# A change to a kernel

A Trainium2 kernel in raw Bass. Each change is traced through the code before it is run; then its result is given, and at the end why.

## The inputs

From the reference program:

~~~python
D_MODEL = 1024
BATCH = 1
SEQ = 512
DEPTH = 1
N_META = 16
ATT_HEADS = 4
ATT_HEAD_DIM = 64
ATT_V_DIM = 2 * ATT_HEAD_DIM
REC_HEADS = 4
REC_DK = 128
REC_DV = 128
ATT_WIDTH = ATT_HEADS * ATT_V_DIM
REC_WIDTH = REC_HEADS * REC_DV
MIX_WIDTH = ATT_WIDTH + REC_WIDTH
COL_SIZES = (
    ATT_HEADS * 2 * ATT_HEAD_DIM,
    ATT_HEADS * 2 * ATT_HEAD_DIM,
    ATT_WIDTH,
    REC_HEADS * REC_DK,
    REC_HEADS * REC_DK,
    REC_WIDTH,
    REC_WIDTH,
)
IN_COLS = sum(COL_SIZES)
SPLIT_POINTS = tuple(int(v) for v in np.cumsum(COL_SIZES)[:-1])
Q_BLOCK = 128
REC_CHUNK = 64
ROPE_THETA = 10000.0
PEER_HEADS = 8
PEER_QUERY_DIM = 256
N_KEYS = 128
N_EXPERTS = N_KEYS * N_KEYS
PEER_TOPK = 16
PEER_BLOCK = 128
EPS = 1e-6
DEPTH_2 = 4
N_MIXERS = 3
EXPAND = 2
D_INNER = EXPAND * D_MODEL
POOL_WINDOWS = (2, 4, 8, 16)
N_POOL_GROUPS = len(POOL_WINDOWS)
POOL_GROUP = D_INNER // N_POOL_GROUPS
CONV_WIDTH = 3
N_HEADS = 16
QK_NOPE_DIM = 128
QK_ROPE_DIM = 64
Q_LORA_RANK = 384
def setup_inputs(seed=0):
    out = dict(first_inputs(seed))
    for name, value in second_inputs(seed + 1).items():
        if name != "x":
            out[name + "_2"] = value
    return out
def setup_inputs(seed=0):
    import zlib
    import numpy as np
    out = dict(_drawn_inputs(seed))
    spreads = {}
    factors = {'diff_lambda_k2': 4.173,
     'pool_norm_2': 2.777,
     'pool_scale_2': 3.941,
     'conv_norm_2': 2.79,
     'mla_norm_2': 8.0,
     'mla_q_norm_2': 8.0,
     'mla_kv_norm_2': 8.0,
     'final_norm_2': 2.795}
    for name, (base, spread) in spreads.items():
        noise = np.random.default_rng([zlib.crc32(name.encode()), seed]).standard_normal(out[name].shape)
        drawn = base * np.exp(spread * noise) if base else spread * noise
        out[name] = __import__('jax').numpy.asarray(drawn.astype(out[name].dtype))
    for name, factor in factors.items():
        out[name] = (out[name] * factor).astype(out[name].dtype)
    return out
~~~

## The kernel

This version passes the check below. Parts that the changes do not touch are left out, as marked.

~~~python
import math
from contextlib import ExitStack
import numpy as np
import concourse.bass as bass
from concourse import mybir
F32 = mybir.dt.float32
F32R = mybir.dt.float32r
BF16 = mybir.dt.bfloat16
PARTS = 3
BATCH = 8
I32 = mybir.dt.int32
U32 = mybir.dt.uint32
# ... lines 13 to 15 left out
P = 128
D = 1024
KD = D // P
T = 512
TT = T // P
M = 16
TM = T + M
# ... lines 23 to 25 left out
HEADS = 4
# ... lines 27 to 36 left out
QL, KL = 3, 2
# ... lines 38 to 56 left out
SLAB_AT, N_FIRST = _starts(_FIRST, 0)
# ... lines 58 to 77 left out
TILE_AT, N_TILES = _starts(
    (("ak", 4), ("aq", 4), ("rf", 4), ("av", 5), ("rq", 4), ("ri", 5), ("rg", 4), ("wo", 8), ("wq", 16), ("sk", 16),
     ("hid", KEYS), ("pin0", 32), ("pgrp0", 16), ("pout0", 8), ("cin", 64), ("cout", 8),
     ("mlat", 6), ("mz", 16), ("mqr", 8), ("mhead", 48), ("mout", 8),
     ("pin1", 32), ("pgrp1", 16), ("pout1", 8)), 0)
# ... lines 83 to 85 left out
    tiles = [("q", 0), ("k", 0), ("q", 1), ("k", 1)] + [("v", t) for t in range(TT)]
# ... lines 87 to 99 left out
def _weight_places(tile):
# ... lines 101 to 103 left out
    first = (QL + KL) * i + (QL if x == "k" else 0)
# ... lines 105 to 168 left out
NORM_I = {name: i for i, (name, _) in enumerate(NORMS)}
NORM_K = dict(NORMS)
NORM_AT, _ = _starts(NORMS, 0)
# ... lines 172 to 182 left out
CONST_AT, N_CONST = _starts(
    (("ident", P), ("rot", P), ("causal", P), ("iota", P), ("invfreq", 1), ("sign", 1)), 0)
# ... lines 185 to 192 left out
        self.eng, self.sem, self.n, self.i, self.per = eng, sem, 0, None, 0
# ... lines 194 to 200 left out
        self.i, self.per, self.start = i, per, self.n
# ... lines 202 to 205 left out
def build(nc, a):
    with ExitStack() as ctx:
        psA = ctx.enter_context(nc.psum_tensor("ring_banks", [P, 4, 512], F32))
        psB = ctx.enter_context(nc.psum_tensor("work_banks", [P, 4, 512], F32))
        psBf = psB[:, :, :].rearrange("p b n -> p (b n)")
# ... lines 211 to 225 left out
        def sem(name):
            return ctx.enter_context(nc.semaphore(name))
# ... lines 228 to 236 left out
        ident16 = halved("ident16", "mask16", P)
        causal16 = halved("causal16", "mask16", P, at=P)
# ... lines 239 to 248 left out
        ident = const[:, 0:P]
# ... lines 250 to 267 left out
        ri = region("ri", TT + 1, T)
# ... lines 269 to 271 left out
        mixed = raw[:, 0:KD * T].rearrange("p (k t) -> p k t", k=KD)
        mixed_lo = rounded("mixed_lo", "raw", KD, T)
        pairT = mixed[:, HEADS:2 * HEADS, :]
# ... lines 275 to 282 left out
        kT = region("kT", HEADS, TM)
        qT = region("qT", HEADS, T)
# ... lines 285 to 287 left out
        av = region("av", TT + 1, T)
        probs = region("probs", 2, TM)
        lgm = over("levels", place["ropt"], GLA_LEVELS + 1, P)
        wgt = region("wgt", TM)
        wT = region("wT", TT + 1, P)
# ... lines 293 to 299 left out
        assert top[0] <= place["av"]
# ... lines 301 to 385 left out
        def raw_parts(name, *columns):
            parts = [nc.alloc_sbuf_tensor_at(f"raw_{name}{i}", [P, n, T], F32R, offset=base + 4 * column)[:]
                     for i, (column, n) in enumerate(columns)]
            def raw(k):
                out = []
                for half in range(2):
                    x, n = half * KD + k, 0
                    for part, (_, size) in zip(parts, columns):
# ... lines 394 to 398 left out
        mix_raw = (place["kT"] + 63) // 64 * 64
# ... lines 400 to 421 left out
        s_ones = sem("ones_set")
        whr = sem("slab_hi_ready")
        split = sem("slab_split")
        split_v_ = sem("slab_split_by_vector")
        xsc = sem("normed_scaled")
        xhi = sem("normed_hi_ready")
# ... lines 428 to 433 stand in the diff
        z_h = sem("gated_split")
        p_vh = sem("v_hi_ready")
        p_vs = sem("v_split")
        loaded = [sem(f"slab{r}_loaded") for r in range(RING)]
        done = sem("tile_computed")
# ... lines 439 to 462 left out
        a_t = sem("att_weights_transposed")
        a_c = sem("att_weights_copied")
        a_o = sem("att_out")
        a_oc = sem("att_out_copied")
# ... lines 467 to 526 left out
        s_out = sem("output_written")
        block = ctx.enter_context(nc.Block())
        def slab(s):
            return whi[s % RING], wlo[s % RING]
        def normed(name, k):
            if name in STREAMED and name != "fin2":
# ... lines 533 to 539 stand in the diff
            return s + 1 - 2 * (s > SLAB_AT["sk"])
        def slab_in(eng, s, i=None, per=RING):
            eng.wait_ge(split_v_ if s in VECTOR_SLABS else split, at(LOW_N[s], i, per))
        @block.sync
        def _(sp):
            def load_slab(src, s, j, i=None):
                if s >= RING:
                    step = 0 if i is None else FREED[s] - FREED[s - RING]
                    sp.wait_ge(done, at(FREED[s - RING], i, step))
                piece = src[j] if i is None else src[bass.ds(i * RING + j, 1)].rearrange("o p n -> p (o n)")
                sp.dma_start(slot[s % RING], piece.rearrange("p (k m) -> p k m", k=8)).then_inc(loaded[s % RING], 16)
            def layer(name, n, first=True):
# ... lines 552 to 554 left out
                for s in range(s0, s0 + min(n, RING) if first else s0):
# ... lines 556 to 558 left out
                if name == "mout":
                    for x in range(RING, n):
                        last, k = OUT_ORDER[8 * (x - RING) + 7]
                        if k == 15:
                            sp.wait_ge(done, TILE_AT["mout"] + last + 1)
# ... lines 564 to 585 left out
            for name, n in _FIRST[1:]:
                layer(name, n)
                if name == "aq":
                    sp.wait_ge(done, TILE_AT["ak"] + 4)
# ... lines 590 to 599 left out
            def next_u(u, i=None):
                s = U_AT + RING + u
                if u < KEYS - RING:
                    sp.wait_ge(done, at(FREED[s - RING], i, 4))
# ... lines 604 to 658 left out
            for name, n in _SECOND:
                layer(name, n, first=name != "pin0")
                if name == "mlat":
                    sp.wait_ge(done, TILE_AT["cout"] + 8)
# ... lines 663 to 668 left out
        def _(pool):
# ... lines 670 to 675 left out
            def split_slabs(s0, n):
                with pool.Fori(0, n // RING) as i:
                    for r in range(RING):
                        split_slab(s0 + r, i)
                for s in range(s0 + n // RING * RING, s0 + n):
                    split_slab(s)
            def split_v(b, gi):
                for r in range(4):
# ... lines 684 to 690 stand in the diff
            pool.wait_ge(g_x, 1)
            pool.tensor_tensor(kd, kd, kk, ALU.mult).then_inc(g_q, 1)
            pool.wait_ge(g_x, 3)
            pool.tensor_tensor(qd, qd, q_rec, ALU.mult).then_inc(g_q, 1)
            split_slabs(SLAB_AT["wo"], SLAB_AT["sk"] - SLAB_AT["wo"])
            split_slabs(U_AT, AHEAD * TT)
# ... lines 697 to 702 left out
            split_slabs(SLAB_AT["mlat"], SLAB_AT["pin1"] - SLAB_AT["mlat"])
# ... lines 704 to 706 left out
        def _(pe):
            def norm(name, meta=False):
                n, k0, kn = NORM_I[name], NORM_AT[name], NORM_K[name]
                if n:
                    pe.wait_ge(msr, NORM_I["fin1"] if name == "pool0" else n)
                if name in STREAMED:
                    pe.wait_ge(squ, k0 + kn)
# ... lines 714 to 717 left out
                for k in range(kn):
                    pe.wait_ge(sqr, k0 + k + 1)
                    if meta:
                        pe.matmul(psB[:, 2, 0:M], ones, sq[:, (k0 + k) % 2, T:TM], start=(k == 0), stop=(k == kn - 1))
                    pe.matmul(psB[:, 3, :], ones, sq[:, (k0 + k) % 2, 0:T],
                              start=(k == 0), stop=(k == kn - 1)).then_inc(squ, 1)
            def spread_tokens(name):
                pe.wait_ge(n_f, STREAMED.index(name) + 1)
                for x in range(2 if name == "pool0" else 1):
                    for c in range(TT):
                        factor = token_rstd[:, x, c:c + 1].to_broadcast([P, P])
                        mm = pe.matmul(psB[:, 2 - x, c * P:(c + 1) * P], factor, ident, start=True, stop=True)
                mm.then_inc(n_sp, 1)
            def sum_heads(first, bank):
                for h in range(HEADS):
                    pe.wait_ge(h_sq, first + h + 1)
# ... lines 734 to 737 left out
            def spread_factor(h, bank):
                for c in range(TT):
                    factor = head_factor[:, h, c:c + 1].to_broadcast([P, P])
                    mm = pe.matmul(psB[:, bank, c * P:(c + 1) * P], factor, ident, start=True, stop=True)
                mm.then_inc(h_sp, 1)
            def free_bank(t, i=None, per=0):
                if t >= RING:
                    pe.wait_ge(out_, at(t - RING + 1, i, per))
                return psA[:, t % RING, :]
# ... lines 747 to 756 left out
            def first_tiles(name):
                s0, t0 = SLAB_AT[FIRST_OF[name]], TILE_AT[FIRST_OF[name]]
                for r in range(RAW_TILES[name]):
# ... lines 760 to 763 left out
                    for k in range(8):
# ... lines 765 to 771 left out
                        if k == 7:
                            mm.then_inc(done, 1)
# ... lines 774 to 777 left out
            def in_halves(bank, r, w, first, second, size, k):
                for part, x in ((1, 0), (0, 1), (0, 0)):
                    start, stop = k == 0 and part == 1, k == 7 and part + x == 0
                    pe.matmul(psA[:, bank, 0:TH], w[part], first[x], start=start, stop=stop)
                    mm = pe.matmul(psB[:, r, 0:size], w[part], second[x], start=start, stop=stop)
                return mm
            def first_tiles_of_all():
                s0 = SLAB_AT["ak"]
# ... lines 786 to 788 left out
                for k in range(8):
# ... lines 790 to 795 left out
                    if k == 7:
                        mm.then_inc(done, 1)
# ... lines 798 to 802 left out
                for r in range(1, 4):
# ... lines 804 to 808 left out
                    mm.then_inc(done, 1)
            def project8(name, n, x=(xh, xlo), between=None, fresh=None, done_tiles=0):
                s0, t0 = SLAB_AT[name], TILE_AT[name]
                def tiles(r0, count, i, first=0):
                    for r in range(r0, r0 + count):
                        slab_in(pe, s0 + first + r, i)
                        free_bank(t0 + first + r, i, 4)
                    for k in range(8):
                        if fresh and r0 == max(done_tiles - 4, 0) and i is None:
                            pe.wait_ge(fresh[0], fresh[1] + k + 1)
                        for r in range(r0, r0 + count):
                            w = pick(slab(s0 + r), k)
                            mm = product(pe, psA[:, (t0 + r) % RING, :], w, pick(x, k, slice(0, T)), k == 0, k == 7)
                            if k == 7:
                                mm.then_inc(done, 1)
# ... lines 824 to 836 left out
                first = 4 if fresh or between else 0
                if n - first >= 4 and (fresh or n > 4):
                    with pe.Fori(0, (n - first) // 4) as i:
                        for r in range(4):
                            tiles(r, 1, i, first)
            def project_with_meta(name):
# ... lines 843 to 845 left out
                for r in range(4):
# ... lines 847 to 851 left out
                    mm.then_inc(done, 1)
            def project16(name, x, ready, base=0):
                s0, t0 = SLAB_AT[name], TILE_AT[name]
                with pe.Fori(0, 2) as i:
                    for r in range(4):
# ... lines 857 to 864 left out
                        mm.then_inc(done, 1)
            def tokens_first(name, meta_bank, between):
                s0, t0 = SLAB_AT[name], TILE_AT[name]
                for r in range(4):
                    between(r)
                    slab_in(pe, s0 + r)
                    for t in range(TT + 1):
                        if r == 0 and t < TT:
                            free_bank(t0 + t)
                        bank = psA[:, (t0 + t) % RING, :] if t < TT else psB[0:M, meta_bank, :]
# ... lines 875 to 878 left out
                    mm.then_inc(done, 1 if r < 3 else 2)
# ... lines 880 to 898 left out
            tokens_first("av", 3, rotate_some)
# ... lines 900 to 902 left out
            pe.wait_ge(out_, TILE_AT["av"] + TT + 1)
            def filler(name, r, k0, k1):
                s0, t = SLAB_AT[name], TILE_AT[name] + r
                if k0 == 0:
                    pe.wait_ge(out_, t)
                bank = psA[:, 0, :]
                if name == "ri":
                    for k in range(k0, k1):
# ... lines 911 to 917 left out
                else:
                    slab_in(pe, s0 + r)
                    for k in range(k0, k1):
                        mm = product(pe, bank, pick(slab(s0 + r), k), pick((xh, xlo), k, slice(0, T)), k == 0, k == 7)
                if k1 == 8:
                    mm.then_inc(done, 1)
            def scores(n):
                h, i = divmod(n, TT)
# ... lines 926 to 944 stand in the diff
                pe.wait_ge(a_w, n + 1)
                if n:
# ... lines 947 to 953 stand in the diff
                if i == 0 and h:
                    pe.wait_ge(a_oc, h)
# ... lines 956 to 962 stand in the diff
                for pair in range(2):
                    if lv:
                        pe.wait_ge(g_c, 2 * lv + pair - 1)
                    for h in (2 * pair, 2 * pair + 1):
                        for c in range(TT):
                            keys = lev[lv % 2][:, h, c * P:(c + 1) * P]
                            late = keys.rearrange("p (b t) -> p b t", t=2 * half)[:, :, half:2 * half]
                            x = (h % 2 * TT + c) * P // 2
                            mm = pe.matmul(psA[:, 1 + pair, x:x + P // 2], keys, late, start=True, stop=True)
                    mm.then_inc(g_a, 1)
            def diagonal(heads):
                for h in heads:
                    pe.wait_ge(g_c, 2 * GLA_LEVELS + h - 1)
                    for c in range(TT):
                        mm = pe.matmul(psA[:, 1 + h % 2, c * P:(c + 1) * P], kk[:, h, c * P:(c + 1) * P],
                                       q_rec[:, h, c * P:(c + 1) * P], start=True, stop=True)
                    mm.then_inc(g_a, 1)
            def turn_keys(h):
                if h >= 2:
                    pe.wait_ge(g_k, h - 1)
                for c in range(TT):
                    mm = pe.transpose(psA[:, 1 + h % 2, c * P:(c + 1) * P], kd[:, h, c * P:(c + 1) * P], ident)
                mm.then_inc(g_t, 1)
            scores(0)
            for n in range(HEADS * TT):
# ... lines 988 to 993 stand in the diff
                    diagonal((0, 1))
                turn(n)
                if n + 1 < HEADS * TT:
                    scores(n + 1)
                else:
                    turn_keys(2)
                    turn_keys(3)
# ... lines 1001 to 1007 stand in the diff
                    pe.wait_ge(g_c, G_COPIES)
# ... lines 1009 to 1014 stand in the diff
                for h in range(HEADS):
                    if n == 0:
                        left, right = kdT[0:M, h, TT, :], ri[0:M, TT, h * P:(h + 1) * P]
                    else:
                        left, right = kdT[:, h, n - 1, :], ri[:, n - 1, h * P:(h + 1) * P]
# ... lines 1020 to 1024 left out
            pe.wait_ge(a_oc, HEADS)
            pe.wait_ge(g_s, TT)
            pe.wait_ge(g_q, 2)
            for h in range(HEADS):
                for c in range(TT):
                    o = psA[:, h, c * P:(c + 1) * P]
                    pe.matmul(o, ri[:, c, h * P:(h + 1) * P], pairT[:, h, c * P:(c + 1) * P], start=True, stop=False)
# ... lines 1032 to 1034 left out
            def attention_half(k):
                pe.wait_ge(m_h, k + 1)
                for r in range(4):
                    product(pe, psA[:, (t0 + r) % RING, :], pick(slab(s0 + r), k), pick((xh, mixed_lo), k), k == 0, False)
# ... lines 1039 to 1057 left out
            for r in range(4):
                for k in range(HEADS, 8):
                    pe.wait_ge(m_h, k + 1)
                    mm = product(pe, psA[:, (t0 + r) % RING, :], pick(slab(s0 + r), k), pick((xh, mixed_lo), k), False, k == 7)
                mm.then_inc(done, 1)
            for r in range(4, 8):
# ... lines 1064 to 1067 left out
                mm.then_inc(done, 1)
# ... lines 1069 to 1074 left out
            for tt in range(TT):
                for b in range(4):
# ... lines 1077 to 1081 left out
                    mm.then_inc(done, 1)
            def ahead_tile(u, i=None, per=4):
# ... lines 1084 to 1088 left out
                mm.then_inc(done, 1)
            for tt in range(TT):
# ... lines 1091 to 1099 left out
                pe.transpose(b[:, 0:P], sel[:, 0, :], ident)
                pe.transpose(b[:, P:2 * P], sel[:, 1, :], ident)
                pe.transpose(b[:, 2 * P:3 * P], gates.rearrange("p h k -> p (h k)"), ident).then_inc(p_tp, 1)
# ... lines 1103 to 1122 left out
            def out_bank(d):
                return psA[:, d, :] if d < 4 else psB[:, d - 4, :]
            def spread(g, gi, first=False):
                b = g % 2
                for r in range(4):
                    pe.wait_ge(p_w, at(4 * g + r + 1, gi, 8))
                    pe.wait_ge(p_vs, at(4 * g + r + 1, gi, 8))
                    for d in range(KD):
                        mm = product(pe, out_bank(d), pick((vhi[b], vlo[b]), r, slice(d * P, (d + 1) * P)),
                                     (ghi[:, b, :, r, :], glo[:, b, r, :]), first and r == 0, False)
# ... lines 1133 to 1145 left out
            spread(0, None, first=True)
# ... lines 1147 to 1152 left out
            def pool_layer(j):
# ... lines 1154 to 1158 left out
                with pe.Fori(0, 2) as i:
                    for r in range(4):
                        slab_in(pe, s0 + r, i)
                        for half in range(2):
# ... lines 1163 to 1168 left out
                            mm.then_inc(done, 1)
# ... lines 1170 to 1187 left out
            for t in range(8):
# ... lines 1189 to 1194 left out
                mm.then_inc(done, 1)
                if t:
                    rotate_queries(t - 1)
            def head_tile(j):
                ln, (x, i) = (lat_hi, lat_lo), HEAD_TILES[j]
                bank = psA[:, j % 2, :]
# ... lines 1201 to 1211 left out
                mm.then_inc(done, 1)
            def mla_scores(s):
                p, n = divmod(s, TT)
                keys, here = (n + 1) * P, slice(n * P, (n + 1) * P)
# ... lines 1216 to 1220 left out
                for e in range(2):
                    pe.matmul(psB[:, e, 0:keys], qh[:, (2 * p + e) % 4, here], kh[:, (2 * p + e) % 4, 0:keys], start=True, stop=False)
                for e in range(2):
                    rows = slice(64 * e, 64 * e + 64)
                    pe.matmul(psB[:, e, 0:keys], qrope[rows, p, here], ropek[rows, 0:keys], start=False, stop=False)
                for e in range(2):
                    mm = pe.matmul(psB[:, e, n * P:keys], ident16, causal16, start=False, stop=True)
                mm.then_inc(m_s, 1)
            def mla_turn(s):
# ... lines 1230 to 1235 left out
                for e in range(2):
                    for kb in range(n + 1):
                        mm = pe.transpose(psB[:, 2 + e, kb * P:(kb + 1) * P], mp[s % 2][:, e, kb * P:(kb + 1) * P], ident)
                mm.then_inc(m_t, 1)
            def mla_weigh(s):
# ... lines 1241 to 1246 left out
                for e in range(2):
                    for kb in range(n + 1):
                        mm = pe.matmul(psA[:, 2 + e, n * P:(n + 1) * P], vh[p // 2 % 2][:, kb, (2 * p + e) % 4, :],
# ... lines 1250 to 1252 left out
            def out_product(x):
# ... lines 1254 to 1265 left out
                mm = product(pe, psA[:, (tout + r) % RING, :], pick(slab(mout + x // 8), x % 8), pick((xx, mz_lo), k, slice(0, T)),
                             k == 0, k == 15)
                if k == 15:
                    mm.then_inc(done, 1)
# ... lines 1270 to 1297 left out
        def _(act):
            def slab_high(s, i=None, per=RING):
                act.wait_ge(loaded[s % RING], at(16 * (s // RING + 1), i, 16 * per // RING))
                act.activation(whi[s % RING], slot[s % RING], ACT.Copy).then_inc(whr, 1)
            def lat_squares(name, first):
                act.wait_ge(out_, TILE_AT["mlat"] + first + NORM_K[name])
                for k in range(NORM_K[name]):
                    x = NORM_AT[name] + k
                    act.wait_ge(squ, x - 1)
                    act.activation(sq[:, x % 2, 0:T], lat[:, first + k, :], ACT.Square).then_inc(sqr, 1)
# ... lines 1308 to 1319 left out
            def norm(name, ready=None, during=(), behind=(), takes=None, ahead=()):
                k0, kn = NORM_AT[name], NORM_K[name]
                for k in range(kn):
                    if k0 + k >= 2:
                        act.wait_ge(squ, k0 + k - 1)
# ... lines 1325 to 1328 left out
                    act.activation(sq[:, (k0 + k) % 2, 0:T], hT[:, k, :], ACT.Square).then_inc(sqr, 1)
# ... lines 1330 to 1341 left out
                def high(k):
                    act.wait_ge(xsc, SPLIT_AT[name] + k + 1)
                    act.activation(xh[:, k, :], normed(name, k), ACT.Copy).then_inc(xhi, 1)
# ... lines 1345 to 1367 left out
                if name == "mix":
                    act.wait_ge(xm_s, 1)
                    act.activation(xmh, xm[:, 0:KD, :], ACT.Copy).then_inc(xm_h, 1)
# ... lines 1371 to 1373 left out
            def take_scaled(name, dst, r, func=ACT.Copy):
                act.wait_ge(scl, SCALED_AT[name] + r + 1)
                act.activation(dst, psA[:, (TILE_AT[FIRST_OF[name]] + r) % RING, :], func).then_inc(out_, 1)
            def take(dst, t, i=None, per=0, func=ACT.Copy, rows=P, bank=None):
                act.wait_ge(done, at(t + 1, i, per))
                act.activation(dst, psA[0:rows, t % RING if bank is None else bank, :], func).then_inc(out_, 1)
            def take_key(r):
                act.wait_ge(scl, SCALED_AT["mix"] + r + 1)
                act.activation(kraw[:, r, 0:M], psB[:, r, TH:TH + M], ACT.Copy)
                act.activation(kraw[:, r, M:M + TH], psA[:, r, 0:TH], ACT.Copy)
                act.activation(kraw[:, r, M + TH:TM], psB[:, r, 0:TH], ACT.Copy).then_inc(out_, 1)
# ... lines 1385 to 1391 left out
            for r in range(4):
                take(qraw[:, r, :], TILE_AT["aq"] + r)
                slab_high(SLAB_AT["rf"] + r)
                if r == 1:
                    act.activation(late[:, 0, :, 0:TH], xh[:, :, TH:T].bitcast(F32), ACT.Copy).then_inc(late_h, 1)
                if r == 2:
                    act.activation(late[:, 0, :, TH:TH + M], xmh.bitcast(F32), ACT.Copy).then_inc(late_h, 1)
            for r in range(4):
                act.wait_ge(done, TILE_AT["rf"] + r + 1)
                act.activation(kk[:, r, 0:TH], psA[:, (TILE_AT["rf"] + r) % RING, 0:TH], ACT.Sigmoid)
                act.activation(kk[:, r, TH:TM], psB[:, r, 0:TH + M], ACT.Sigmoid).then_inc(out_, 1)
                slab_high(SLAB_AT["av"] + r)
            act.wait_ge(s_f, 1)
            act.activation(cum, cum, ACT.Ln).then_inc(s_g, 1)
            for r in range(3):
                slab_high(SLAB_AT["rq"] + r)
# ... lines 1408 to 1413 stand in the diff
                i = n % TT
                keys = M + (i + 1) * P
                act.wait_ge(a_m, n + 1)
# ... lines 1417 to 1424 stand in the diff
                t = TILE_AT[name] + r
                if name == "ri":
                    take(ri[:, r, :] if r < TT else ri[0:M, TT, :], t, rows=P if r < TT else M, bank=0)
                else:
                    take((q_rec if name == "rq" else gate)[:, r, :], t, bank=0)
            def take_keys(h):
                act.wait_ge(g_t, h + 1)
                act.activation(kdT[:, h, 0:TT, :], psA[:, 1 + h % 2, :].rearrange("p (a b) -> p a b", b=P), ACT.Copy).then_inc(g_k, 1)
# ... lines 1433 to 1443 stand in the diff
                act.wait_ge(a_t, n + 1)
# ... lines 1445 to 1451 stand in the diff
                    take_keys(2)
# ... lines 1453 to 1461 stand in the diff
                        slab_high(SLAB_AT["ri"] + r)
                    elif (name, r) == ("ri", TT):
                        for x in range(RING):
                            slab_high(SLAB_AT["rg"] + x)
                    elif name == "rg":
                        slab_high(SLAB_AT["wo"] + r)
# ... lines 1468 to 1470 left out
                if n == FIRST_LEVEL + GLA_LEVELS + 1:
                    act.wait_ge(g_kd, 1)
                    act.activation(kd, kd, ACT.Exp).then_inc(g_x, 1)
                if n == FIRST_LEVEL + GLA_LEVELS + 2:
                    act.activation(el[:, :, 0:TT], cum[:, :, P - 1:T:P], ACT.Exp).then_inc(g_x, 1)
                    act.wait_ge(g_c, 2 * GLA_LEVELS)
                    act.activation(qd, cum[:, :, 0:T], ACT.Exp).then_inc(g_x, 1)
# ... lines 1478 to 1480 left out
                    act.wait_ge(a_oc, HEADS - 1)
                    for x in range(HEADS - 1):
                        act.activation(head_sq[x], mixed[:, x, :], ACT.Square).then_inc(h_sq, 1)
                if n == HEADS * TT - 1:
                    act.activation(head_sq[h], psA[:, 3, :], ACT.Square).then_inc(h_sq, 1)
# ... lines 1486 to 1491 left out
            for h in range(HEADS):
                act.wait_ge(g_o, h + 1)
                act.activation(head_sq[h], psA[:, h, :], ACT.Square).then_inc(h_sq, 1)
# ... lines 1495 to 1513 left out
            def gate_exp(tt):
                act.wait_ge(p_ge, tt + 1)
                act.activation(gates, gates, ACT.Exp).then_inc(p_gx, 1)
            def take_slots(tt):
                act.wait_ge(p_tp, tt + 1)
                for x, dst in enumerate((it_, jt_, gt_)):
                    mm = act.activation(dst[:, tt * P:(tt + 1) * P], psB[:, tt % 2, x * P:(x + 1) * P], ACT.Copy)
# ... lines 1521 to 1552 left out
            def stages(t0, i):
                for t in (t0, t0 + 1):
                    if t >= 2:
                        act.wait_ge(p_gw[t % 2], at(16 * PIECES * (t // 2), i, 16 * PIECES))
                    for c in range(STAGE // 4):
                        q = c % 4
                        act.wait_ge(p_om, at(STAGE // 4 * t + c + 1, i, STAGE // 2))
                        act.activation(stage[t % 2].rearrange("p g r t -> p (g r) t")[:, :, 4 * c:4 * c + 4]
                                       .rearrange("p j t -> p t j"),
                                       psB[:, q, :].rearrange("p (t j) -> p t j", j=P), ACT.Copy).then_inc(p_st, 1)
# ... lines 1563 to 1567 left out
            def split_v_hi(g, gi):
                b = g % 2
                act.wait_ge(p_v[b], at(16 * (g // 2 + 1), gi, 16))
                for r in range(4):
                    act.activation(vhi[b][:, r, :], vbuf[b][:, r, :], ACT.Copy).then_inc(p_vh, 1)
# ... lines 1573 to 1587 left out
            def pool_layer(j):
                s0 = SLAB_AT[f"pin{j}"]
                t0 = TILE_AT[f"pin{j}"]
                def first(r):
# ... lines 1592 to 1595 left out
                norm(f"pool{j}", ready=(out_, TILE_AT["mout"]) if j else (p_ya, 0),
                     during=rest_of_out if j else (), behind=(s0 + 2, s0 + 3) if j else (), takes=first)
# ... lines 1598 to 1613 left out
            norm("conv", ready=(out_, TILE_AT["pout0"]), during=pairs(cin - 16), behind=(cin + 2, cin + 3),
                 takes=lambda x: take_scaled("conv", cbuf[:, x, :], x, func=ACT.Silu if x == 3 else ACT.Copy))
            def conv_turn(m, i):
                if m:
                    act.wait_ge(c_y, at(m, i, 1))
                for x in range(4):
                    take(cbuf[:, x, :], TILE_AT["cin"] + 4 * m + x, i, 4, func=ACT.Silu if x == 3 else ACT.Copy)
# ... lines 1621 to 1631 left out
            def lat_highs(name, first):
                for k in range(NORM_K[name]):
                    act.wait_ge(xsc, SPLIT_AT[name] + k + 1)
                    act.activation(lat_hi[:, first + k, :], latn[:, first + k, :], ACT.Copy).then_inc(xhi, 1)
# ... lines 1636 to 1668 left out
            def mla_exp(s):
                keys, x = (s % TT + 1) * P, s % 2
# ... lines 1671 to 1673 left out
                for e in range(2):
                    act.activation(mp[x][:, e, 0:keys], psB[:, e, 0:keys], ACT.Exp, bias=mneg[:, x, e:e + 1],
                                   scale=MLA_SCALE, accum_out=msum[:, x, e:e + 1]).then_inc(m_p, 1)
            def copy_turned(s):
# ... lines 1678 to 1681 left out
                act.activation(mpT[:, :, 0:n + 1, :], psB[:, 2:4, 0:(n + 1) * P].rearrange("p e (a b) -> p e a b", b=P),
                               ACT.Copy).then_inc(m_c, 1)
# ... lines 1684 to 1707 left out
        def _(dve):
# ... lines 1709 to 1730 left out
            def token_factors(name):
                first = int(name == "pool0")
                if first:
# ... lines 1734 to 1738 left out
                dve.tensor_scalar(token_ms[:, first, :], sums_at[:, 0, :], 1.0 / D, EPS, ALU.mult, ALU.add).then_inc(msr, 1)
# ... lines 1740 to 1755 left out
                if name in FIRST_OF:
                    step(dve.tensor_copy(rstd[:, 0:T], psB[:, 2, :]))
                    if first:
                        step(dve.tensor_copy(first_rstd, psB[:, 1, :]))
                    step.wait()
            def scale_first(name, r):
                t = TILE_AT[FIRST_OF[name]] + r
                dve.wait_ge(done, t + 1)
                if name == "mix":
                    dve.tensor_tensor(psA[:, r, 0:TH], psA[:, r, 0:TH], rstd[:, 0:TH], ALU.mult)
                    dve.tensor_tensor(psB[:, r, 0:TH + M], psB[:, r, 0:TH + M], rstd[:, TH:TM], ALU.mult).then_inc(scl, 1)
                    return
                dve.tensor_tensor(psA[:, t % RING, :], psA[:, t % RING, :], rstd[:, 0:T], ALU.mult).then_inc(scl, 1)
            def norm(name, src, dst, g, meta=False, width=D):
                k0, kn = NORM_AT[name], NORM_K[name]
# ... lines 1771 to 1773 left out
                else:
                    dve.wait_ge(squ, k0 + kn)
# ... lines 1776 to 1782 left out
                if NORM_I[name]:
                    dve.wait_ge(xnr, k0)
# ... lines 1785 to 1793 left out
                for k in range(kn):
# ... lines 1795 to 1798 left out
                    if name in STREAMED and wide and k >= banks:
                        dve.wait_ge(xnr, k0 + k - banks + 1)
# ... lines 1801 to 1840 left out
            def add_tiles(name, then, upto=0):
                s0, t0 = SLAB_AT[name], TILE_AT[name]
                for k in range(KD):
                    dve.wait_ge(done, t0 + k + 1)
                    dve.tensor_tensor(hT[:, k, :], hT[:, k, :], psA[:, (t0 + k) % RING, :], ALU.add).then_inc(out_, 1)
# ... lines 1846 to 1872 left out
            step(dve.tensor_copy(ident16, ident))
            step(dve.tensor_copy(causal16, causal))
# ... lines 1875 to 1898 left out
            step(dve.tensor_tensor(kT[:, :, 0:M], kmeta, cmeta, ALU.mult))
            step.wait()
            dve.tensor_tensor(kT[:, :, 0:M], kT[:, :, 0:M], rmeta, ALU.add).then_inc(s_mrope, 1)
            dve.wait_ge(s_mrope, 1)
            for j in range(2 * HEADS):
                dve.wait_ge(s_perm, j + 1)
                if j:
                    dve.wait_ge(s_rope, j)
                raw, dst = (kraw[:, j, M:TM], kT[:, j, M:TM]) if j < HEADS else (qraw[:, j - HEADS, :], qT[:, j - HEADS, :])
                step(dve.tensor_tensor(ropt[:, 0:T], psB[:, j % 2, :], sinA[:, M:TM], ALU.mult))
                step(dve.tensor_tensor(dst, raw, cosA[:, M:TM], ALU.mult))
                step.wait()
                dve.tensor_tensor(dst, dst, ropt[:, 0:T], ALU.add).then_inc(s_rope, 1)
# ... lines 1912 to 1918 stand in the diff
                step(dve.tensor_reduce(smax, pair, AX_X, ALU.max))
                step.wait()
                dve.tensor_scalar(nmax, smax, -0.125, None, ALU.mult).then_inc(a_m, 1)
            def weights(n):
                keys = M + (n % TT + 1) * P
                dve.wait_ge(a_p, n + 1)
# ... lines 1925 to 1930 left out
                step(dve.tensor_scalar(probs[:, 1, 0:keys], probs[:, 1, 0:keys], rsum[:, 1:2], None, ALU.mult))
                step.wait()
                if n:
                    dve.wait_ge(a_t, n)
                dve.scalar_tensor_tensor(wgt[:, 0:keys], probs[:, 0, 0:keys], rsum[:, 0:1], probs[:, 1, 0:keys],
# ... lines 1936 to 1963 left out
            def pairs_of(lv):
                half = P >> (lv + 1)
                late = lgm[:, lv, :].bitcast(U32).rearrange("p (b t) -> p b t", t=2 * half)[:, :, half:2 * half]
                for pair in range(2):
                    dve.wait_ge(g_a, 2 * lv + pair + 1)
                    if lv:
                        dve.wait_ge(g_c, 2 * lv + pair - 1)
                    dst = pairT[:, 2 * pair:2 * pair + 2, :].rearrange("p h (c b t) -> p (h c) b t", c=TT, t=2 * half)
                    dve.copy_predicated(dst[:, :, :, half:2 * half],
                                        late.unsqueeze(1).to_broadcast([P, 2 * TT, P // (2 * half), half]),
                                        psA[:, 1 + pair, :].rearrange("p (x b t) -> p x b t", x=2 * TT, t=half)).then_inc(g_c, 1)
            def diagonal(heads):
                mask = lgm[:, GLA_LEVELS, :].bitcast(U32).unsqueeze(1).to_broadcast([P, TT, P])
                for h in heads:
                    dve.wait_ge(g_a, 2 * GLA_LEVELS + h + 1)
                    dve.wait_ge(g_c, 2 * GLA_LEVELS - 1 + h // 2)
                    dve.copy_predicated(pairT[:, h, :].rearrange("p (c t) -> p c t", t=P), mask,
                                        psA[:, 1 + h % 2, :].rearrange("p (c t) -> p c t", t=P)).then_inc(g_c, 1)
# ... lines 1982 to 2019 left out
            def split_mixed(x):
                step(dve.tensor_copy(xh[:, x, 0:T], mixed[:, x, :]))
                step.wait()
                dve.tensor_tensor(mixed_lo[:, x, :], mixed[:, x, :], xh[:, x, 0:T].bitcast(F32), ALU.subtract).then_inc(m_h, 1)
            factor_of_heads(1, 0)
            dve.wait_ge(g_gs, 1)
            for h in range(HEADS):
                dve.wait_ge(h_sq, HEADS + h + 1)
                dve.scalar_tensor_tensor(mixed[:, HEADS + h, :], psA[:, h, :], pcol("rec", h), gate[:, h, :],
                                         ALU.mult, ALU.mult).then_inc(n_m, 1)
            dve.wait_ge(done, TILE_AT["rg"] + 4)
            for h in range(HEADS):
                dve.wait_ge(h_sp, h + 1)
                m = mixed[:, h, :]
# ... lines 2034 to 2037 left out
            for h in range(HEADS):
                dve.wait_ge(n_m, h + 1)
                dve.wait_ge(h_sp, HEADS + h + 1)
                m = mixed[:, HEADS + h, :]
# ... lines 2042 to 2050 left out
            def best16(rows):
                first, cut, second = [], [], []
                for row, rest, best, where in rows:
                    first.append(step(dve.max(best[:, 0:8], row)))
                for x, (row, rest, best, where) in enumerate(rows):
                    step.wait(first[x])
# ... lines 2057 to 2179 left out
            def pool_layer(j):
# ... lines 2181 to 2226 left out
                with dve.Fori(0, 2) as i:
                    step.enter(i, 8)
                    for r in range(8):
                        dve.wait_ge(done, at(t0 + r + 1, i, 8))
# ... lines 2231 to 2333 left out
            def mla_max(s):
                keys, x = (s % TT + 1) * P, s % 2
# ... lines 2336 to 2339 left out
            def mla_weights(s):
                keys, x = (s % TT + 1) * P, s % 2
# ... lines 2342 to 2347 left out
            def mla_gate(p):
                dve.wait_ge(m_v, TT * (p + 1))
                dve.tensor_tensor(mz[:, 2 * p:2 * p + 2, :], psA[:, 2:4, :], mz[:, 2 * p:2 * p + 2, :], ALU.mult).then_inc(m_z, 1)
# ... lines 2351 to 2415 left out
    w1 = np.concatenate([rows[n] if n in rows else _slabs(_tiles(part[n])) for n in ("ak", "aq", "rf", "av", "rq", "ri", "rg")] +
                        [_slabs(_tiles(x["w_out"][0])), _slabs(_tiles(x["peer_w_query"][0])), sub])
# ... lines 2418 to 2431 left out
    tiles = np.concatenate([v[:, h, 0:P].reshape(-1, P, P) for h in range(MLA_HEADS) for v in (qup, kvup)])
# ... lines 2433 to 2465 left out
~~~

## The check

Each version is built for the chip and then run in the instruction-level simulator with its race detector on. The run must end, and the outputs must be finite and agree with the reference within bounds. A version can fail by a data race, a semaphore race, a deadlock, NaN or inf, wrong values, a read of memory that it has not written, or a refusal by the build. The simulator fills memory that was never written with NaN and refuses most reads of bytes that still belong to an earlier tile.

## Change 1, to the kernel above

~~~diff
--- before.py
+++ after.py
@@ -428,6 +428,8 @@
         xm_s = sem("meta_scaled")
         xm_h = sem("meta_hi_ready")
         xm_l = sem("meta_split")
+        av_z = sem("att_meta_values_zeroed")
+        a_x = sem("att_overflow")
         late_h = sem("late_tokens_hi_copied")
         late_l = sem("late_tokens_lo_copied")
         m_h = sem("mixed_split")
@@ -533,7 +535,10 @@
                 return psB[:, (0, 1)[k % 2] if name == "mla" else (0, 1, 3)[k % 3], :]
             return xn[:, k, 0:T]
         def meta_turned(i):
-            return psB[0:M, 3, T - P:T] if i < TT - 1 else psB[0:M, 1, P:2 * P]
+            return psB[:, 3, T - P:T] if i < TT - 1 else psB[:, 1, P:2 * P]
+        def scores_of(i, p):
+            first = p * (2 * T if i < TT - 1 else 2 * T - M)
+            return psBf[:, first:first + M + (i + 1) * P]
         def pick(parts, *index):
             return tuple(p[(slice(None),) + index] for p in parts)
         def slab_n(s):
@@ -684,7 +689,10 @@
                     pool.wait_ge(p_vh, at(4 * b + r + 1, gi, 8))
                     pool.tensor_tensor(vlo[b][:, r, :], vbuf[b][:, r, :], vhi[b][:, r, :].bitcast(F32),
                                        ALU.subtract).then_inc(p_vs, 1)
-            split_slabs(0, SLAB_AT["ri"])
+            split_slabs(0, SLAB_AT["av"])
+            pool.wait_ge(done, TILE_AT["ak"] + 4)
+            pool.memset(av[:, TT, :], 0.0).then_inc(av_z, 1)
+            split_slabs(SLAB_AT["av"], SLAB_AT["ri"] - SLAB_AT["av"])
             pool.wait_ge(s_rope, 2 * HEADS)
             pool.memset(pairT, 0.0).then_inc(g_z, 1)
             split_slabs(SLAB_AT["ri"], 4)
@@ -926,19 +934,27 @@
                 keys = M + (i + 1) * P
                 if n:
                     pe.wait_ge(a_p, n)
-                if i == TT - 1:
-                    pe.wait_ge(a_c, n)
-                cuts = [0, keys] if i < TT - 1 else [0, T, keys]
-                for k0, k1 in zip(cuts, cuts[1:]):
+                def queries(p, k0, k1, stop=False):
+                    q = qT[64 * p:64 * p + 64, h, i * P:(i + 1) * P]
+                    return pe.matmul(scores_of(i, p)[:, k0:k1], q, kT[64 * p:64 * p + 64, h, k0:k1], start=True, stop=stop)
+                def late_keys(p, k0, k1):
+                    c0 = max(k0, keys - P)
+                    return pe.matmul(scores_of(i, p)[:, c0:k1], ident16, causal16[:, c0 - keys + P:k1 - keys + P],
+                                     start=False, stop=True)
+                if i < TT - 1:
                     for p in range(2):
-                        q = qT[64 * p:64 * p + 64, h, i * P:(i + 1) * P]
-                        pe.matmul(psBf[:, 2 * T * p + k0:2 * T * p + k1], q, kT[64 * p:64 * p + 64, h, k0:k1],
-                                  start=True, stop=False)
-                for k0, k1 in zip(cuts, cuts[1:]):
-                    c0 = max(k0, keys - P)
+                        queries(p, 0, keys)
                     for p in range(2):
-                        mm = pe.matmul(psBf[:, 2 * T * p + c0:2 * T * p + k1], ident16, causal16[:, c0 - keys + P:k1 - keys + P],
-                                       start=False, stop=True)
+                        mm = late_keys(p, 0, keys)
+                else:
+                    queries(0, T, keys)
+                    late_keys(0, T, keys).then_inc(a_x, 1)
+                    queries(0, 0, T)
+                    queries(1, M, keys)
+                    pe.wait_ge(a_x, h + 1)
+                    queries(1, 0, M, stop=True)
+                    late_keys(0, 0, T)
+                    mm = late_keys(1, M, keys)
                 mm.then_inc(a_s, 1)
             def turn(n):
                 i = n % TT
@@ -947,7 +963,7 @@
                     pe.wait_ge(a_c, n)
                 for kb in range(i + 1):
                     pe.transpose(psB[:, 3, kb * P:(kb + 1) * P], wgt[:, M + kb * P:M + (kb + 1) * P], ident)
-                pe.transpose(meta_turned(i), wgt[:, 0:M], ident).then_inc(a_t, 1)
+                pe.transpose(meta_turned(i), wgt[:, 0:P], ident).then_inc(a_t, 1)
             def weigh(n):
                 h, i = divmod(n, TT)
                 pe.wait_ge(a_c, n + 1)
@@ -956,7 +972,7 @@
                 o = psA[:, 3, i * P:(i + 1) * P]
                 for kb in range(i + 1):
                     pe.matmul(o, av[:, kb, h * P:(h + 1) * P], wT[:, kb, :], start=(kb == 0), stop=False)
-                pe.matmul(o, av[0:M, TT, h * P:(h + 1) * P], wT[0:M, TT, :], start=False, stop=True).then_inc(a_o, 1)
+                pe.matmul(o, av[:, TT, h * P:(h + 1) * P], wT[:, TT, :], start=False, stop=True).then_inc(a_o, 1)
             def level(lv):
                 pe.wait_ge(g_l, lv + 1)
                 half = P >> (lv + 1)
@@ -988,6 +1004,8 @@
                 lv = n - FIRST_LEVEL
                 for part in FILL.get(n, ()):
                     filler(*part)
+                if n:
+                    weigh(n - 1)
                 if 0 <= lv < GLA_LEVELS:
                     level(lv)
                 if lv == GLA_LEVELS:
@@ -1001,7 +1019,6 @@
                     for h in range(HEADS):
                         mm = pe.transpose(psB[0:M, 0, h * P:(h + 1) * P], kd[:, h, T:TM], ident)
                     mm.then_inc(g_t, 1)
-                weigh(n)
                 if lv == GLA_LEVELS:
                     diagonal((2, 3))
                 if n == HEADS * TT - 2:
@@ -1009,6 +1026,7 @@
                     pe.wait_ge(g_q, 1)
                     turn_keys(0)
                     turn_keys(1)
+            weigh(HEADS * TT - 1)
             filler("rg", 3, 0, 8)
             pe.wait_ge(g_k, HEADS + 1)
             for n in range(TT):
@@ -1408,6 +1426,7 @@
             act.wait_ge(done, TILE_AT["av"] + TT + 1)
             for t in range(TT):
                 act.activation(av[:, t, :], psA[:, (TILE_AT["av"] + t) % RING, :], ACT.Copy).then_inc(out_, 1)
+            act.wait_ge(av_z, 1)
             act.activation(av[0:M, TT, :], psB[0:M, 3, :], ACT.Copy).then_inc(out_, 1)
             slab_high(SLAB_AT["rq"] + 3)
             def exps(n):
@@ -1417,8 +1436,7 @@
                 if n:
                     act.wait_ge(a_w, n)
                 for p in range(2):
-                    at0 = 2 * T * p
-                    mm = act.activation(probs[:, p, 0:keys], psBf[:, at0:at0 + keys], ACT.Exp,
+                    mm = act.activation(probs[:, p, 0:keys], scores_of(i, p), ACT.Exp,
                                         bias=nmax[:, p:p + 1], scale=0.125, accum_out=ssum[:, p:p + 1])
                 mm.then_inc(a_p, 1)
             def take_filler(name, r):
@@ -1433,11 +1451,16 @@
             def level_exp(lv):
                 act.wait_ge(g_d, lv + 1)
                 act.activation(lev[lv % 2], lev[lv % 2], ACT.Exp).then_inc(g_e, 1)
+            def take_attention(n):
+                act.wait_ge(a_o, n + 1)
+                act.activation(mixed[:, n // TT, :], psA[:, 3, :], ACT.Copy).then_inc(a_oc, 1)
             exps(0)
             for n in range(HEADS * TT):
                 h, i = divmod(n, TT)
                 if n in FILLED:
                     take_filler(*FILLED[n])
+                if n and i == 0:
+                    take_attention(n - 1)
                 lv = n - FIRST_LEVEL + 1
                 if 0 <= lv < GLA_LEVELS:
                     level_exp(lv)
@@ -1445,7 +1468,7 @@
                 if n:
                     act.wait_ge(a_o, n)
                 act.activation(wT[:, 0:i + 1, :], psB[:, 3, 0:(i + 1) * P].rearrange("p (a b) -> p a b", b=P), ACT.Copy)
-                act.activation(wT[0:M, TT, :], meta_turned(i), ACT.Copy).then_inc(a_c, 1)
+                act.activation(wT[:, TT, :], meta_turned(i), ACT.Copy).then_inc(a_c, 1)
                 if n + 1 < HEADS * TT:
                     exps(n + 1)
                 else:
@@ -1453,9 +1476,8 @@
                     take_keys(3)
                     act.wait_ge(g_t, HEADS + 1)
                     act.activation(kdT[0:M, :, TT, :], psB[0:M, 0, :].rearrange("p (h b) -> p h b", b=P), ACT.Copy).then_inc(g_k, 1)
-                if i == TT - 1:
-                    act.wait_ge(a_o, n + 1)
-                    act.activation(mixed[:, h, :], psA[:, 3, :], ACT.Copy).then_inc(a_oc, 1)
+                if n == HEADS * TT - 1:
+                    take_attention(n)
                 if n in FILLED:
                     name, r = FILLED[n]
                     if name == "rq":
@@ -1912,7 +1934,8 @@
             def maxima(n):
                 i = n % TT
                 keys = M + (i + 1) * P
-                pair = psBf.rearrange("p (a n) -> p a n", a=2)[:, :, 0:keys]
+                apart = 2 * T if i < TT - 1 else 2 * T - M
+                pair = psBf[:, 0:2 * apart].rearrange("p (a n) -> p a n", a=2)[:, :, 0:keys]
                 dve.wait_ge(a_s, n + 1)
                 if n and i == 0:
                     dve.wait_ge(a_c, n)
~~~

### Trace

1. Hunks in order.
- New semaphores `av_z`, `a_x`.
- `meta_turned` widens from 16 to 128 partitions; new `scores_of(i, p)` starts half 1 at 1024, or at 1008 for i = 3.
- Pool: `memset(av[:, TT, :], 0.0)` after `done >= TILE_AT["ak"] + 4`, incrementing `av_z`.
- PE `scores`: the wait `a_c >= n` for i = 3 goes; i = 3 gets a new matmul order and a self-wait on `a_x`.
- PE `turn`: transposes `wgt[:, 0:P]`.
- PE `weigh`: last matmul contracts over 128 rows.
- PE loop: `weigh` moves to the next trip, plus one call after the loop.
- ACT: waits `av_z`; `exps` reads `scores_of`; `take_attention` moves to the next trip; `wT[:, TT, :]` copied whole.
- DVE `maxima`: stride `apart`.

2. Banks of the scores, 512 fp32 columns per bank in `psBf`. For i = 0, 1, 2, keys = 144, 272, 400: half 0 in bank 0, half 1 at 1024 in bank 2, as before. For i = 3, keys = 528. Half 0 covers 0:528, bank 0 plus 512:528 in bank 1. Half 1 covers 1008:1536; its first 16 columns, 1008:1024, end bank 1 and the rest fills bank 2 exactly. Each matmul lies in one bank. `queries(1, M, keys)` pairs output 1024:1536 with keys 16:528. Bank 3 is no longer written by `scores`, which is what the removed `a_c` wait guarded: it protected the copy of turn(n-1) out of bank 3. Bank 1 still holds `meta_turned(3)` at columns 128:256 from the previous head, copied at `a_c` = n-3; `turn(n-1)` has already waited `a_c >= n-1`, so that read is finished.

3. Written-bits in bank 1. Can a second `start=True` spoil an open group? The Trainium skill, PSUM — Partial Sum Buffer, states that a first matmul clears the bits of the whole bank on the quadrants written and leaves the data. `queries(0, T, keys)` opens 512:528, `late_keys(0, T, keys)` (c0 = 512, `causal16[:, 112:128]`) adds and closes it. Only then comes `queries(1, 0, M, stop=True)`, which clears bits, overwrites 1008:1024 and is never added to; 512:528 keeps its data. `late_keys(0, 0, T)` adds onto 400:512 of bank 0 with `causal16[:, 0:112]`; `late_keys(1, M, keys)` has c0 = 400, columns 1408:1536 of bank 2, `causal16[:, 0:128]`. Both land on bits set by their own queries. Meta keys need no mask.

4. Row tiles in bank 1. Half 0 uses rows 0:64, half 1 rows 64:128, and that same page warns that two row tiles writing one bank need software ordering. `a_x` rises once per head, on the completion of `late_keys(0, T, keys)`: values 1, 2, 3, 4 at n = 3, 7, 11, 15, matching `pe.wait_ge(a_x, h + 1)`. The Trainium skill, TensorE: Matmul & The Clock Gate, states that matmuls finish in program order, so the increment also covers `queries(0, T, keys)`. The next increment lies after the wait on the same queue, so only one increment can meet it.

5. Readers. For i = 3, `pair` spans 0:2016 as two rows of 1008, cut to 528: 0:528 and 1008:1536, equal to `scores_of`. All columns were written in step 3. The `exps` reads agree. `a_s` hangs on the last matmul.

6. Wider transpose. `wgt[:, 0:128]` is inside 0:keys for the smallest keys, 144, and written by `weights(n)` before `a_w >= n + 1`. The output `psB[:, 3, 384:512]` is clear of the blocks 0:(i+1)·128 for i ≤ 2; for i = 3 it is bank 1, 128:256. Does it collide with `exps(n)` reading bank 1? `a_w` follows `a_p >= n + 1`, so no. `scores(n+1)` after i = 3 writes banks 0 and 2 while ACT copies from 3 and 1. For n = 2, `scores(3)` writes banks 0 to 2 while ACT copies bank 3, disjoint. Rows 16:128 of `wT[:, TT, :]` hold finite weights, to be multiplied by zeros.

7. The zeros. `region("av", TT + 1, T)` has 128 partitions. The memset is ordered before ACT's write of rows 0:16 by `act.wait_ge(av_z, 1)`, and before `weigh` through `a_c`, later on ACT. Does it overwrite bytes still in use? The wait covers the four "ak" tiles, and the passing kernel's `sp.wait_ge(done, TILE_AT["ak"] + 4)` marks the same point for a load. The lines placing `av` against earlier tensors are left out; the printed `assert top[0] <= place["av"]` places it above something unprinted. Deadlock: the "ak" tiles need only slabs below `SLAB_AT["av"]`, split before the wait. Slab counts: ak, aq, rf are 4 each, so 12 then 8 slabs, multiples of the ring of 4, and the `Fori` grouping stays aligned.

8. Deferred `weigh`. PE order: trip n runs filler, weigh(n-1), level, turn(n), scores(n+1). ACT trip n: take_filler, take_attention, level_exp, wait `a_t >= n+1`, wait `a_o >= n`, copy to `wT`, `a_c` = n+1, exps(n+1). `wT` is overwritten only after weigh(n-1) completes (`a_o >= n`); weigh(n-1) waits `a_c >= n`, given in ACT trip n-1. `turn(n)` still waits `a_c >= n`. Cycle test: filler of trip n waits `out_ >= t`, from an earlier take_filler, which ACT issues first in its trip; take_filler(n) waits on filler(n), ahead of weigh(n-1) on PE. No loop there.

9. Head boundary, n = 4. weigh(3) runs in PE trip 4, `a_o` = 4. ACT trip 4 runs `take_attention(3)`: waits `a_o >= 4`, `a_oc` = 1. weigh(4) in PE trip 5 waits `a_oc >= 1` before reopening `psA[:, 3, :]`. `a_oc` reaches 1, 2, 3 at trips 4, 8, 12. The later `act.wait_ge(a_oc, HEADS - 1)` sits under `if n == FIRST_LEVEL + GLA_LEVELS + 2:`, whose two constants are left out; it needs a trip of 12 or later, and before the change a trip of 11 or later. `level_exp` now follows take_attention, which depends on weigh(n-1), itself ahead of `level(lv)` on PE; no cycle forms.

10. Last trip, n = 15. PE: weigh(14), turn(15), `turn_keys(2)`, `turn_keys(3)`, the meta transposes into `psB[0:M, 0, ...]`, then weigh(15) after the loop. `turn_keys(2)` waits `g_k >= 1`, from take_keys(0) in lines left out, unmoved. weigh(15) waits `a_c >= 16`, raised before take_keys(2). ACT then waits `a_o >= 16` in `take_attention(15)`, `a_oc` = 4, meeting `pe.wait_ge(a_oc, HEADS)`. The Square of `psA[:, 3, :]` still follows that wait. For lv == GLA_LEVELS, `diagonal((2, 3))` and `turn_keys(0)` have their own waits on `g_c` and `g_q` and write banks 1 and 2 of `psA`, apart from `weigh`'s bank 3. Before the change `weigh(n)` also implied `a_c >= n+1` for them; they touch neither `wT` nor `psB`.

11. Weighing. No printed line shows a fault. The riskiest new access is the half-1 write into bank 1 beside half 0's tail, closed by `pe.wait_ge(a_x, h + 1)`; next is the memset of `av[:, TT, :]`, ordered by the `done` wait and `av_z`, with its placement unprinted. A race there or a stall at the `a_oc` wait remains possible but unsupported. The forecast is a pass.

Verdict before the run: it passes the check (chance of passing: 66 in 100).

### Result

The version passed the check. It also gave the right result on a Trainium2 chip.

## Why change 1 passed

A near version failed with a data race:

~~~text
PsumBankConflict: PSUM bank conflict (core 0): PE WRITE(work_banks) and the earlier PE WRITE(work_banks) both use PSUM bank 5, partitions 0-31, and nothing orders them: the earlier instruction is PE instruction #752 and engine PE is only synchronized with PE instructions through #719. PSUM collision: two Tensor Engine matmuls from different row tiles (stationary operands at SBUF partitions 64 and 0, tiling mode 64x128) write the same PSUM bank quadrant (partitions 0-127 and 0-127) without ordering. The PE array runs different row tiles of one tiling mode concurrently; on trn2 this is NRT error 1004 (PSUM_COLLISION) at 4 or more fp32 columns per matmul and silently wrong sums at 1-2 columns.
[cut]
~~~

From that version to this one:

~~~diff
--- before.py
+++ after.py
@@ -430,4 +430,5 @@
         xm_l = sem("meta_split")
         av_z = sem("att_meta_values_zeroed")
+        a_x = sem("att_overflow")
         late_h = sem("late_tokens_hi_copied")
         late_l = sem("late_tokens_lo_copied")
@@ -934,16 +935,25 @@
                 if n:
                     pe.wait_ge(a_p, n)
-                cuts = [((0, keys),)] * 2 if i < TT - 1 else [((0, T), (T, keys)), ((0, M), (M, keys))]
-                for x in range(len(cuts[0])):
+                def queries(p, k0, k1, stop=False):
+                    q = qT[64 * p:64 * p + 64, h, i * P:(i + 1) * P]
+                    return pe.matmul(scores_of(i, p)[:, k0:k1], q, kT[64 * p:64 * p + 64, h, k0:k1], start=True, stop=stop)
+                def late_keys(p, k0, k1):
+                    c0 = max(k0, keys - P)
+                    return pe.matmul(scores_of(i, p)[:, c0:k1], ident16, causal16[:, c0 - keys + P:k1 - keys + P],
+                                     start=False, stop=True)
+                if i < TT - 1:
                     for p in range(2):
-                        k0, k1 = cuts[p][x]
-                        q = qT[64 * p:64 * p + 64, h, i * P:(i + 1) * P]
-                        pe.matmul(scores_of(i, p)[:, k0:k1], q, kT[64 * p:64 * p + 64, h, k0:k1], start=True, stop=False)
-                for p in range(2):
-                    for k0, k1 in cuts[p]:
-                        c0 = max(k0, keys - P)
-                        if c0 < k1:
-                            mm = pe.matmul(scores_of(i, p)[:, c0:k1], ident16, causal16[:, c0 - keys + P:k1 - keys + P],
-                                           start=False, stop=True)
+                        queries(p, 0, keys)
+                    for p in range(2):
+                        mm = late_keys(p, 0, keys)
+                else:
+                    queries(0, T, keys)
+                    late_keys(0, T, keys).then_inc(a_x, 1)
+                    queries(0, 0, T)
+                    queries(1, M, keys)
+                    pe.wait_ge(a_x, h + 1)
+                    queries(1, 0, M, stop=True)
+                    late_keys(0, 0, T)
+                    mm = late_keys(1, M, keys)
                 mm.then_inc(a_s, 1)
             def turn(n):
~~~

The danger lies in the new layout for `i = TT - 1`. `scores_of(i, p)` starts half 1 at `2 * T - M` = 1008, so its first 16 columns, 1008:1024, share bank 1 of `psB` with half 0's tail, 512:528. Half 0 takes `qT` rows 0:64, half 1 rows 64:128: two row tiles. The Trainium skill, PSUM — Partial Sum Buffer, says that different row tiles must not write one bank at the same time and that software has to order them. `late_keys(0, T, keys).then_inc(a_x, 1)` and `pe.wait_ge(a_x, h + 1)` supply that order before `queries(1, 0, M, stop=True)`.

The near version has no `a_x`. Its loop over `cuts` issues half 1 with `(0, M)`, then at once half 0 with `(T, keys)`, both into bank 1. The message reports two PE writes from stationary operands at partitions 64 and 0 into bank 5, likely `psB` bank 1 behind four `psA` banks and likely this pair. Message and skill agree on error 1004; no run of the near version on a chip is shown. The kernel before the change started half 1 at `2 * T`, so the halves used banks 0-1 and 2-3 and never shared one.

The trace in hindsight. The forecast was right. Step 4 decided it: it found both row tiles in bank 1 and closed the case with `pe.wait_ge(a_x, h + 1)`, values 1 to 4 at n = 3, 7, 11, 15; the near version's conflict confirms that risk. No step's conclusion is found false. One detail in step 10 is loose: it names `turn_keys(0)` under `lv == GLA_LEVELS`, but the printed code calls it under `if n == HEADS * TT - 2:`; the waits and banks it gives for the call are right. Steps 7, 9 and 10 rested on left-out lines: the placement of `av`, the values of the constants in the condition over `act.wait_ge(a_oc, HEADS - 1)`, and the call of `take_keys(0)`. The pass settles these: no race at the memset, no stall at `a_oc` or `g_k`.

To carry over. When a change packs matmul outputs so that two of one tiling mode, with stationary operands at different start partitions, land in one PSUM bank quadrant, compute the bank of each column range and look for a completion increment and a TensorE wait, or an explicit drain, between the two writes. Queue order does not separate row tiles of one tiling mode.
